# Contraction rows of the chunk-state (kv) matmuls in the gated linear attention phase

A Trainium2 kernel in raw Bass, reviewed for correctness before it was run.

## The reference

~~~python
import jax, jax.numpy as jnp
from jax import lax
import numpy as np
D_MODEL = 1024
BATCH = 1
SEQ = 512
DEPTH = 2
CTX_LEN = 256
GRID_W = 64
N_POOL_GROUPS = 4
POOL_GROUP = 128
POOL_WIDTH = N_POOL_GROUPS * POOL_GROUP
POOL_WINDOWS = (2, 4, 8, 16)
GLA_HEADS = 4
GLA_DK = 64
GLA_DV = 128
GLA_KW = GLA_HEADS * GLA_DK
GLA_VW = GLA_HEADS * GLA_DV
GATE_RANK = 16
GATE_TAU = 16.0
CHUNK = 64
D_FF = 2816
N_MOD = 9
EPS = 1e-6
OFF_K = 0
OFF_V = OFF_K + GLA_KW
OFF_AF = OFF_V + GLA_VW
OFF_AB = OFF_AF + GATE_RANK
OFF_Q = OFF_AB + GATE_RANK
OFF_R = OFF_Q + GLA_KW
OFF_POOL = OFF_R + GLA_VW
OFF_GP = OFF_POOL + POOL_WIDTH
OFF_GG = OFF_GP + D_MODEL
IN_COLS = OFF_GG + D_MODEL
kernel_name = "hybrid_pool_gla_macaron_dit"
def rmsnorm(x, w):
    xf = x.astype(jnp.float32)
    y = xf * lax.rsqrt(jnp.mean(xf * xf, axis=-1, keepdims=True) + EPS)
    return (y * w.astype(jnp.float32)).astype(x.dtype)
def modulate(x, w, shift, scale):
    return rmsnorm(x, w) * (1 + scale) + shift
def modulation(cond, w_mod, b_mod):
    m = jax.nn.silu(cond) @ w_mod + b_mod
    return jnp.split(m, N_MOD, axis=-1)
def swiglu(h, w_up, w_down):
    a, b = jnp.split(h @ w_up, 2, axis=-1)
    return (jax.nn.silu(a) * b) @ w_down
def box_mean(u, w, axis):
    n = u.shape[axis]
    cs = jnp.cumsum(u.astype(jnp.float32), axis=axis)
    pad = [(0, 0)] * u.ndim
    pad[axis] = (1, 0)
    cs = jnp.pad(cs, pad)
    t = jnp.arange(n)
    lo = jnp.clip(t - w // 2, 0, n)
    hi = jnp.clip(t + w // 2, 0, n)
    s = jnp.take(cs, hi, axis=axis) - jnp.take(cs, lo, axis=axis)
    shape = [1] * u.ndim
    shape[axis] = n
    cnt = (hi - lo).astype(jnp.float32).reshape(shape)
    return (s / cnt).astype(u.dtype)
def pool_mix(u, grid, pool_w, pool_scale):
    B, L, _ = u.shape
    outs = []
    for gi, w in enumerate(POOL_WINDOWS):
        ug = u[..., gi * POOL_GROUP:(gi + 1) * POOL_GROUP]
        if grid:
            rows = L // GRID_W
            ugr = ug.reshape(B, rows, GRID_W, POOL_GROUP)
            m = box_mean(box_mean(ugr, w, 1), w, 2).reshape(B, L, POOL_GROUP)
        else:
            m = box_mean(ug, w, 1)
        outs.append(m - ug)
    p = jnp.stack(outs, axis=2)
    y = jnp.einsum('blgp,gpq->blgq', p, pool_w).reshape(B, L, POOL_WIDTH)
    return y * pool_scale
def to_heads(t, d):
    B, L, _ = t.shape
    return t.reshape(B, L, GLA_HEADS, d).transpose(0, 2, 1, 3)
def log_forget(a_low, w_up, b):
    return jax.nn.log_sigmoid((a_low @ w_up + b).astype(jnp.float32)) / GATE_TAU
def gla_kvg(proj, lp):
    k = to_heads(proj[..., OFF_K:OFF_V], GLA_DK)
    v = to_heads(proj[..., OFF_V:OFF_AF], GLA_DV)
    g_f = to_heads(log_forget(proj[..., OFF_AF:OFF_AB], lp['w_af_up'], lp['b_af']), GLA_DK)
    g_b = to_heads(log_forget(proj[..., OFF_AB:OFF_Q], lp['w_ab_up'], lp['b_ab']), GLA_DK)
    return k, v, g_f, g_b
def flip_seq(t):
    return jnp.flip(t, axis=2)
def gla_chunked(q, k, v, g, s0, inclusive):
    f32 = jnp.float32
    B, H, L, dk = q.shape
    dv = v.shape[-1]
    n = L // CHUNK
    qc = q.astype(f32).reshape(B, H, n, CHUNK, dk)
    kc = k.astype(f32).reshape(B, H, n, CHUNK, dk)
    vc = v.astype(f32).reshape(B, H, n, CHUNK, dv)
    b = jnp.cumsum(g.astype(f32).reshape(B, H, n, CHUNK, dk), axis=3)
    b_last = b[:, :, :, -1:, :]
    q_t = qc * jnp.exp(b)
    k_t = kc * jnp.exp(-b)
    k_end = kc * jnp.exp(b_last - b)
    mask = jnp.tril(jnp.ones((CHUNK, CHUNK), bool), 0 if inclusive else -1)
    att = jnp.where(mask, jnp.einsum('bhncd,bhnmd->bhncm', q_t, k_t), 0.0)
    o = jnp.einsum('bhncm,bhnme->bhnce', att, vc)
    kv = jnp.einsum('bhncd,bhnce->bhnde', k_end, vc)
    decay = jnp.exp(b_last[:, :, :, 0, :])
    def step(s, inp):
        kv_n, dec_n = inp
        return s * dec_n[..., None] + kv_n, s
    _, s_prev = lax.scan(step, s0.astype(f32), (jnp.moveaxis(kv, 2, 0), jnp.moveaxis(decay, 2, 0)))
    s_prev = jnp.moveaxis(s_prev, 0, 2)
    o = o + jnp.einsum('bhncd,bhnde->bhnce', q_t, s_prev)
    return o.reshape(B, H, L, dv).astype(v.dtype)
def gla_final_state(k, v, g):
    f32 = jnp.float32
    b = jnp.cumsum(g.astype(f32), axis=2)
    dec = jnp.exp(b[:, :, -1:, :] - b)
    return jnp.einsum('bhld,bhle->bhde', k.astype(f32) * dec, v.astype(f32))
def context_states(proj, lp):
    k, v, g_f, g_b = gla_kvg(proj, lp)
    s_f = gla_final_state(k, v, g_f)
    s_b = gla_final_state(flip_seq(k), flip_seq(v), flip_seq(g_b))
    return s_f, s_b
def gla_branch(proj, s_f0, s_b0, lp):
    k, v, g_f, g_b = gla_kvg(proj, lp)
    q = to_heads(proj[..., OFF_Q:OFF_R], GLA_DK) * (GLA_DK ** -0.5)
    o_f = gla_chunked(q, k, v, g_f, s_f0, True)
    o_b = flip_seq(gla_chunked(flip_seq(q), flip_seq(k), flip_seq(v), flip_seq(g_b), s_b0, False))
    o = rmsnorm(o_f + o_b, lp['gla_norm_w'])
    B, H, L, _ = o.shape
    o = o.transpose(0, 2, 1, 3).reshape(B, L, GLA_VW)
    return o * jax.nn.silu(proj[..., OFF_R:OFF_POOL])
def token_mixer(h, grid, s_f0, s_b0, lp):
    proj = h @ lp['w_in']
    y_gla = gla_branch(proj, s_f0, s_b0, lp) @ lp['w_br_gla']
    y_pool = pool_mix(proj[..., OFF_POOL:OFF_GP], grid, lp['pool_w'], lp['pool_scale']) @ lp['w_br_pool']
    merged = jax.nn.sigmoid(proj[..., OFF_GP:OFF_GG]) * y_pool + jax.nn.sigmoid(proj[..., OFF_GG:IN_COLS]) * y_gla
    return merged @ lp['w_out'], proj
def setup_inputs(seed: int = 0) -> dict:
    key = jax.random.key(seed)
    ks = jax.random.split(key, 24)
    f32 = jnp.float32
    L = DEPTH
    def nrm(k, shape, fan):
        return jax.random.normal(k, shape, f32) * (fan ** -0.5)
    def near_one(k, shape):
        return 1.0 + 0.02 * jax.random.normal(k, shape, f32)
    def small(k, shape, s):
        return s * jax.random.normal(k, shape, f32)
    return {
        "x": jax.random.normal(ks[0], (BATCH, SEQ, D_MODEL), f32),
        "c": jax.random.normal(ks[1], (BATCH, D_MODEL), f32),
        "ctx": jax.random.normal(ks[2], (BATCH, CTX_LEN, D_MODEL), f32),
        "c_ctx": jax.random.normal(ks[3], (D_MODEL,), f32),
        "w_mod": nrm(ks[4], (L, D_MODEL, N_MOD * D_MODEL), D_MODEL),
        "b_mod": small(ks[5], (L, N_MOD * D_MODEL), 0.02),
        "norm_w": near_one(ks[6], (L, 3, D_MODEL)),
        "ffn1_up": nrm(ks[7], (L, D_MODEL, 2 * D_FF), D_MODEL),
        "ffn1_down": nrm(ks[8], (L, D_FF, D_MODEL), D_FF),
        "w_in": nrm(ks[9], (L, D_MODEL, IN_COLS), D_MODEL),
        "w_af_up": nrm(ks[10], (L, GATE_RANK, GLA_KW), GATE_RANK),
        "b_af": small(ks[11], (L, GLA_KW), 0.1),
        "w_ab_up": nrm(ks[12], (L, GATE_RANK, GLA_KW), GATE_RANK),
        "b_ab": small(ks[13], (L, GLA_KW), 0.1),
        "gla_norm_w": near_one(ks[14], (L, GLA_DV)),
        "pool_w": nrm(ks[15], (L, N_POOL_GROUPS, POOL_GROUP, POOL_GROUP), POOL_GROUP),
        "pool_scale": near_one(ks[16], (L, POOL_WIDTH)),
        "w_br_pool": nrm(ks[17], (L, POOL_WIDTH, D_MODEL), POOL_WIDTH),
        "w_br_gla": nrm(ks[18], (L, GLA_VW, D_MODEL), GLA_VW),
        "w_out": nrm(ks[19], (L, D_MODEL, D_MODEL), D_MODEL),
        "ffn2_up": nrm(ks[20], (L, D_MODEL, 2 * D_FF), D_MODEL),
        "ffn2_down": nrm(ks[21], (L, D_FF, D_MODEL), D_FF),
        "final_norm_w": near_one(ks[22], (D_MODEL,)),
    }
def reference(x, c, ctx, c_ctx, w_mod, b_mod, norm_w, ffn1_up, ffn1_down, w_in, w_af_up, b_af,
              w_ab_up, b_ab, gla_norm_w, pool_w, pool_scale, w_br_pool, w_br_gla, w_out,
              ffn2_up, ffn2_down, final_norm_w):
    B = x.shape[0]
    zero_state = jnp.zeros((B, GLA_HEADS, GLA_DK, GLA_DV), jnp.float32)
    for l in range(DEPTH):
        last = l == DEPTH - 1
        lp = {
            'w_in': w_in[l], 'w_af_up': w_af_up[l], 'b_af': b_af[l], 'w_ab_up': w_ab_up[l],
            'b_ab': b_ab[l], 'gla_norm_w': gla_norm_w[l], 'pool_w': pool_w[l],
            'pool_scale': pool_scale[l], 'w_br_pool': w_br_pool[l], 'w_br_gla': w_br_gla[l],
            'w_out': w_out[l],
        }
        nw = norm_w[l]
        sh1, sc1, g1, sh2, sc2, g2, sh3, sc3, g3 = modulation(c[:, None, :], w_mod[l], b_mod[l])
        ch1, cs1, cg1, ch2, cs2, cg2, ch3, cs3, cg3 = modulation(c_ctx[None, None, :], w_mod[l], b_mod[l])
        x = x + 0.5 * g1 * swiglu(modulate(x, nw[0], sh1, sc1), ffn1_up[l], ffn1_down[l])
        ctx = ctx + 0.5 * cg1 * swiglu(modulate(ctx, nw[0], ch1, cs1), ffn1_up[l], ffn1_down[l])
        hc = modulate(ctx, nw[1], ch2, cs2)
        if last:
            s_f, s_b = context_states(hc @ w_in[l][:, :OFF_Q], lp)
        else:
            yc, projc = token_mixer(hc, False, zero_state, zero_state, lp)
            s_f, s_b = context_states(projc, lp)
            ctx = ctx + cg2 * yc
            ctx = ctx + 0.5 * cg3 * swiglu(modulate(ctx, nw[2], ch3, cs3), ffn2_up[l], ffn2_down[l])
        yx, _ = token_mixer(modulate(x, nw[1], sh2, sc2), True, s_f, s_b, lp)
        x = x + g2 * yx
        x = x + 0.5 * g3 * swiglu(modulate(x, nw[2], sh3, sc3), ffn2_up[l], ffn2_down[l])
    return rmsnorm(x, final_norm_w)
_drawn_inputs = setup_inputs
def setup_inputs(seed=0):
    import zlib
    import numpy as np
    out = dict(_drawn_inputs(seed))
    spreads = {}
    factors = {'b_af': 3.124, 'b_ab': 3.597, 'gla_norm_w': 8.0, 'pool_scale': 6.014, 'final_norm_w': 2.82}
    for name, (base, spread) in spreads.items():
        noise = np.random.default_rng([zlib.crc32(name.encode()), seed]).standard_normal(out[name].shape)
        drawn = base * np.exp(spread * noise) if base else spread * noise
        out[name] = __import__('jax').numpy.asarray(drawn.astype(out[name].dtype))
    for name, factor in factors.items():
        out[name] = (out[name] * factor).astype(out[name].dtype)
    return out
~~~

## The kernel before

This version passed the check below.

Parts that the change does not touch are left out, as marked.

~~~python
from contextlib import ExitStack
import numpy as np
import concourse.bass as bass
from concourse import mybir
P = 128
D = 1024
SEQ = 512
CTX = 256
NT = SEQ + CTX
DEPTH = 2
GRID_W = 64
GRID_H = SEQ // GRID_W
WINDOWS = (2, 4, 8, 16)
HEADS = 4
DK = 64
DV = 128
KW = HEADS * DK
VW = HEADS * DV
RANK = 16
TAU = 16.0
CHUNK = 64
D_FF = 2816
N_MOD = 9
EPS = 1e-6
POOLW = 512
OFF_K = 0
OFF_V = OFF_K + KW
OFF_AF = OFF_V + VW
OFF_Q = OFF_AF + 2 * RANK
OFF_R = OFF_Q + KW
OFF_POOL = OFF_R + VW
OFF_GP = OFF_POOL + POOLW
OFF_GG = OFF_GP + D
DC = D // P
NCH = NT // CHUNK
NBLK = NT // P
XBLK = SEQ // P
MODC = N_MOD * DC
MODJ = MODC // 2
START_JOBS = 2 * DC // 2
THIRDS = ((0, 8), (8, 8), (16, 6))
SQ_ADDED = DC - 2
FIRST_BANKS = (4, 0, 1, 2)
POOL_REC = GRID_H + GRID_W
POOL_PAD = GRID_H * (GRID_W + 8)
# ... lines 46 to 48 left out
ALU = mybir.AluOpType
ACT = mybir.ActivationFunctionType
ds = bass.ds
ROW_BMOD, ROW_NORM = 0, MODC
ROW_BAF = ROW_NORM + 3 * DC
ROW_BAB = ROW_BAF + 2
ROW_GN = ROW_BAB + 2
ROW_PS = ROW_GN + 1
ROW_X1 = ROW_PS + 4
ROW_X2 = ROW_X1 + DC
ROWS = (ROW_X2 + DC, ROW_X2)
BOTH = ((0, SEQ), (SEQ, CTX))
LATENT = ((0, SEQ),)
# ... lines 62 to 96 left out
PROJ_JOBS = {2: [("z", 0)], 3: [("z", 1)], 4: [("z", 2)], 5: [("z", 3)],
             6: [("vt", 0), ("vt", 1)], 7: [("vt", 2), ("vt", 3)] + [("pw", g) for g in range(4)]}
MISC = 12
FWD = [*range(SEQ // CHUNK, NCH), *range(SEQ // CHUNK)]
BWD = [*range(NCH - 1, SEQ // CHUNK - 1, -1), *range(SEQ // CHUNK - 1, -1, -1)]
# ... lines 102 to 109 left out
def build(nc, t):
    plan = make_plan()
    ctx = ExitStack()
    def sem(name):
        return ctx.enter_context(nc.semaphore(name))
    def sb(name, shape, dt=F32):
        return ctx.enter_context(nc.sbuf_tensor(name, shape, dt))
# ... lines 117 to 131 left out
    class Layout:
        def __init__(self):
            self.stack, self.n = ExitStack(), 0
        def __call__(self, name, shape, dt=F32):
            return self.stack.enter_context(nc.sbuf_tensor(name, shape, dt))
# ... lines 137 to 169 left out
    kq = lay("kq", [P, 4, NT])
    vt = lay("vt", [P, NBLK, VW])
    rsil = lay("rsil", [P, 4, NT])
    bsum = lay("bsum", [P, 4, NT])
# ... lines 174 to 187 left out
    kt = lay("kt", [P, 2, NT])
    kpad = lay("kpad", [P, 2, NBLK, 2, P])
    states = lay("states", [P, 2, NCH, DV])
    lay.skip(6, "pad_gla")
    lay.skip(48 + 24, "pad_gla2")
# ... lines 193 to 208 left out
    ps = ctx.enter_context(nc.psum_tensor("ps", [P, 8 * 512], F32))
    def bank(b, c0=0, n=512):
        return ps[:, 512 * b + c0:512 * b + c0 + n]
    def pair_ps(b, s, part, rows=P):
# ... lines 213 to 227 left out
    set_up = sem("set_up")
    vec_t = sem("vec_t")
    vec_ready = sem("vec_ready")
    cond_ready = sem("cond_ready")
    xt_ready = sem("xt_ready")
    xt_used = sem("xt_used")
    mod_loaded = [sem(f"mod_loaded{i}") for i in range(2)]
    first_loaded = [sem(f"first_loaded{i}") for i in range(START_JOBS)]
    first_row = sem("first_row")
    first_t = sem("first_t")
    mod_step = sem("mod_step")
    mod_sum = sem("mod_sum")
    mod_done = sem("mod_done")
    sq_ready = sem("sq_ready")
    sq_used = sem("sq_used")
    var_ready = sem("var_ready")
    std_ready = sem("std_ready")
    rec_ready = sem("rec_ready")
    bc_ready = sem("bc_ready")
    ht_ready = sem("ht_ready")
    hhi_ready = sem("hhi_ready")
    h_ready = sem("h_ready")
    pooled = sem("pooled")
    misc_ready = sem("misc_ready")
    misc_free = sem("misc_free")
    z_abs = sem("z_abs")
    z_log = sem("z_log")
    yp_hi = sem("yp_hi")
    b_ready = sem("b_ready")
    gla_zero = sem("gla_zero")
    d_ready = sem("d_ready")
    eend_ready = sem("eend_ready")
    e_ready = sem("e_ready")
    prep_ready = sem("prep_ready")
    kend_ready = sem("kend_ready")
    kend_t = sem("kend_t")
    kpad_ready = sem("kpad_ready")
    kv_ready = sem("kv_ready")
    kv_used = sem("kv_used")
    s_ready = sem("s_ready")
    att_ready = sem("att_ready")
    o_ready = sem("o_ready")
    o_used = sem("o_used")
    osq_ready = sem("osq_ready")
    ovar_ready = sem("ovar_ready")
    ostd_ready = sem("ostd_ready")
    orec_ready = sem("orec_ready")
    obc_ready = sem("obc_ready")
    oscaled = sem("oscaled")
    oy_ready = sem("oy_ready")
    yghi_ready = sem("yghi_ready")
    yg_ready = sem("yg_ready")
    merge_ready = sem("merge_ready")
    out_t = sem("out_t")
    out_row = sem("out_row")
    stored = sem("stored")
    pool_step = sem("pool_step")
    dve_step = sem("dve_step")
    act_step = sem("act_step")
    def repeat(eng, start, end, first, body):
        if first and start < end:
            body(start)
            start += 1
        if end - start == 1:
            body(start)
        elif end > start:
            with eng.Fori(start, end) as i:
                body(i)
    def segments(ph):
        if ph is plan[-1]:
            return [(a, a + 1, False) for a in range(ph["pairs"] // 2)]
        j0 = 1 if ph is plan[0] else 0
        j = j0 + ph["jobs"] // 2
        return [(a, b, w) for a, b, w in ((0, j0, False), (j0, j, True), (j, ph["pairs"] // 2, False)) if a < b]
    def at_least(eng, s, value):
        if not isinstance(value, int) or value > 0:
            eng.wait_ge(s, value)
    def first_mod_columns(j):
        n = START_JOBS - 2
        return first_mod[:, j] if j < n else modraw[:, j - n]
    def first_mod_ps(j):
        b = FIRST_BANKS[j // 2]
        return ps[0:2, 512 * b + 2 * P * (j % 2):512 * b + 2 * P * (j % 2 + 1)]
    class Steps:
        def __init__(self, eng, s):
            self.eng, self.s, self.n = eng, s, 0
        def link(self, ins):
            self.n += 1
            ins.then_inc(self.s, 1)
            self.eng.wait_ge(self.s, self.n)
    def last_norm_out(ph):
        return (ph["kind"] == "down" and ph["third"] == 2) or ph["kind"] == "out"
    norm_of = {}
    for n_, ph_ in enumerate([p for p in plan if last_norm_out(p)]):
        norm_of[(ph_["layer"], ph_["kind"], ph_["ffn"])] = n_ + 1
    def m_base(l, ffn, third=0):
        hidden = sum(n for _, n in THIRDS)
        return hidden * (2 * l + ffn) + DC * (l + ffn) + sum(n for _, n in THIRDS[:third])
    def m_base_merge(l):
        return m_base(l, 1) - DC
    def h_base(a):
        return 2 * DC * a - DC * max(0, a - (4 * DEPTH - 2))
    def follows_norm(ph):
        return ph["kind"] in ("proj", "gates") or (ph["kind"] == "up" and ph["third"] == 0)
    def second_unit(ph):
        unit = ph["unit"] + 1
        return unit, unit % 4, unit % 2
    def is_split_ahead(ph, i, h, s):
        return follows_norm(ph) and isinstance(i, int) and i == h == 0 and s == 1
    def peeled(ph, a):
        return (a == 0 and follows_norm(ph)) or (a == 1 and ph is plan[0])
    def proj_tensor(pe, l, u0, p0, unit_products, first_pair):
        unit, misc = u0, MISC * l
        for n, units in enumerate(proj_pairs()):
            pair = p0 + n
            pe.wait_ge(pair_free, pair - 1)
            if n == 0:
                first_pair(unit, pair % 2, BOTH, h_base(4 * l + 1))
                unit += 2
                continue
            for s, (what, _, _, _) in enumerate(units):
                outs = [(pt, pair_ps(pair % 2, s, pt)) for pt in parts_of("proj", l, what)]
                mm = unit_products(unit, unit % 2, DC, hhi, hlo, outs, None)
                mm.then_inc(w_used, 1)
                unit += 1
            for job, g in PROJ_JOBS.get(n, []):
                at_least(pe, misc_free, misc)
                if job == "z":
                    pr, d = g // 2, g % 2
                    pe.wait_ge(pair_free, p0 + 2)
                    pe.wait_ge(s_mix, 16 * 5 * (l + 1))
                    for t0, c in BOTH:
                        mm = nc.tensor.matmul(ps[:, 3072 + t0:3072 + t0 + c],
                                              wup[0:2 * RANK, d, pr * P:(pr + 1) * P],
                                              alow[0:2 * RANK, t0:t0 + c], start=True, stop=True)
                elif job == "vt":
                    pe.wait_ge(pair_free, p0 + (6, 7)[g // 2])
                    for b in range(NBLK):
                        mm = nc.tensor.transpose(bank(6, b * P, P), vf[:, g % 2, b * P:(b + 1) * P], ident[:])
                else:
                    pe.wait_ge(pooled, 4 * l + g + 1)
                    for t0, c in parts_of("proj", l, "u"):
                        mm = nc.tensor.matmul(ps[:, 3072 + t0:3072 + t0 + c], poolw[:, g, :],
                                              u[:, g, t0:t0 + c], start=True, stop=True)
                mm.then_inc(misc_ready, 1)
                misc += 1
    def blocks(l):
        return NBLK if l < DEPTH - 1 else XBLK
    def o_before(l, pr):
        return 2 * sum(blocks(i) for i in range(l)) + pr * blocks(l)
    KV_STEPS = NCH - 1
    def gla_tensor(pe, l, p0):
        pe.wait_ge(pair_free, p0 + 9)
        pe.wait_ge(misc_free, MISC * (l + 1))
        def transpose_kend(pr, d):
            pe.wait_ge(kend_ready, 4 * l + 2 * pr + d + 1)
            if pr and d:
                pe.wait_ge(kpad_ready, 4 * l + 3)
            for b in range(NBLK):
                mm = nc.tensor.transpose(kend_bank(pr, d, b * P, P), ex[:, d, 2, b * P:(b + 1) * P], ident[:])
            mm.then_inc(kend_t, 1)
        for d in range(2):
            transpose_kend(0, d)
        for pr in range(2):
            ob, nb, kv0 = o_before(l, pr), blocks(l), (2 * l + pr) * KV_STEPS
            def scores(b):
                at_least(pe, att_ready, ob + b - 1)
                for d in range(2):
                    mm = nc.tensor.matmul(bank(6 + b % 2, d * 2 * P, 2 * P), kt[:, d, b * P:(b + 1) * P],
                                          qbd[:, d, :, b * P:(b + 1) * P], start=True, stop=True)
                mm.then_inc(s_ready, 1)
            def kv_products(s):
                at_least(pe, kv_used, kv0 + s - 1)
                for d, order in enumerate((FWD, BWD)):
                    c = order[s]
                    mm = nc.tensor.matmul(bank(4 + s % 2, d * 2 * P, 2 * P), kpad[:, d, c // 2, c % 2, :],
                                          vt[:, c // 2, 2 * pr * DV:2 * (pr + 1) * DV], start=True, stop=True)
                mm.then_inc(kv_ready, 1)
            pe.wait_ge(kpad_ready, 4 * l + 2 * pr + 2)
            for s in range(KV_STEPS):
                if s == 3:
                    pe.wait_ge(prep_ready, 4 * l + 2 * pr + 2)
                    pe.wait_ge(gla_zero, 2 * (l + 1))
                    scores(0)
                    scores(1)
                kv_products(s)
            pe.wait_ge(kv_used, kv0 + KV_STEPS)
            for b in range(nb):
                pe.wait_ge(att_ready, ob + b + 1)
                at_least(pe, o_used, ob + b - 1)
                o = bank(b % 2, 0, 2 * P)
                terms = [(o[:, h * P:(h + 1) * P], vt[:, b, (2 * pr + h) * DV:(2 * pr + h + 1) * DV],
                          att[:, b % 2, h * P:(h + 1) * P]) for h in range(2)]
                for half in range(2):
                    c = 2 * b + half
                    for d, order in enumerate((FWD, BWD)):
                        if c != order[0]:
                            terms.append((o.rearrange("p (h c) -> p h c", h=2)[:, :, half * CHUNK:(half + 1) * CHUNK],
                                          states[:, d, c, :],
                                          qbd[:, d, :, c * CHUNK:(c + 1) * CHUNK]))
                for n, (out, lhsT, rhs) in enumerate(terms):
                    mm = nc.tensor.matmul(out, lhsT, rhs, start=(n == 0), stop=(n == len(terms) - 1),
                                          skip_group_check=True)
                mm.then_inc(o_ready, 1)
                if b + 2 < nb:
                    scores(b + 2)
                if pr == 0 and b in (1, 2):
                    transpose_kend(1, b - 1)
        for h in range(HEADS):
            pe.wait_ge(osq_ready, 4 * l + h + 1)
            for b in range(nb):
                mm = nc.tensor.matmul(bank(7, h * NBLK + b, 1), osq[:, h, b * P:(b + 1) * P], ones[:, 0:1],
                                      start=True, stop=True)
        mm.then_inc(ovar_ready, 1)
    def kend_bank(pr, d, c0, n):
        return bank(2 * d if pr == 0 else 2, c0, n)
    def onorm_ps(h, buf):
        c = 3072 if h in (0, 3) else 1536 * (1 - buf) + NT * (h - 1)
        return ps[:, c:c + NT]
    def onorm_tensor(pe, l, buf, heads):
        pe.wait_ge(orec_ready, l + 1)
        for h in heads:
            if h == 3:
                pe.wait_ge(oy_ready, 4 * l + 1)
            for b in range(blocks(l)):
                mm = nc.tensor.transpose(onorm_ps(h, buf)[:, b * P:(b + 1) * P],
                                         tok[:, h * NBLK + b:h * NBLK + b + 1].to_broadcast([P, P]), ident[:])
            mm.then_inc(obc_ready, 1)
    def w_load_count(unit, slot4):
        return 4 * unit + (16 - 4 * slot4)
    def proj_scalar(act, steps, l, u0, p0, split_hi):
        unit, misc = u0, MISC * l
        for n, units in enumerate(proj_pairs()):
            for s in range(1 if n else 2, len(units) + 1):
                split_hi(unit + s, (unit + s) % 4, (unit + s) % 2)
            unit += len(units)
            buf, what = (p0 + n) % 2, units[0][0]
            parts = parts_of("proj", l, what)
            if what in "akur":
                act.wait_ge(w_used, unit)
                act.wait_ge(pair_free, p0 + n)
                for s, (_, _, m, idx) in enumerate(units):
                    for pt in parts:
                        t0, c = pt
                        dst = {"a": alow[0:m, t0:t0 + c], "k": kq[:, idx % 4, t0:t0 + c], "u": u[:, idx % 4, t0:t0 + c],
                               "r": rsil[:, idx % 4, t0:t0 + c]}[what]
                        ins = nc.scalar.activation(dst, pair_ps(buf, s, pt, m), ACT.Silu if what == "r" else ACT.Copy)
                ins.then_inc(pair_free, 1)
            for job, g in PROJ_JOBS.get(n, []):
                misc += 1
                if job == "z":
                    pr, d = g // 2, g % 2
                    row = (ROW_BAF, ROW_BAB)[d] + pr
                    act.wait_ge(misc_ready, misc)
                    at_least(act, b_ready, 4 * l + g)
                    nc.scalar.activation(z[:, 0, :], ps[:, 3072:3072 + NT], ACT.Abs,
                                         bias=vecs[:, l, row:row + 1]).then_inc(z_abs, 1)
                    act.wait_ge(z_abs, 4 * l + g + 1)
                    steps.link(nc.scalar.activation(z[:, 0, :], z[:, 0, :], ACT.Exp, scale=-1.0))
                    nc.scalar.activation(z[:, 0, :], z[:, 0, :], ACT.Ln, bias=1.0).then_inc(z_log, 1)
                elif job == "pw":
                    act.wait_ge(misc_ready, misc)
                    act.wait_ge(misc_free, MISC * l + 8)
                    c = sum(pt[1] for pt in parts_of("proj", l, "u"))
                    nc.scalar.activation(yphi[:, g * NT:g * NT + c], ps[:, 3072:3072 + c], ACT.Copy,
                                         scale=vecs[:, l, ROW_PS + g:ROW_PS + g + 1]).then_inc(yp_hi, 1)
    def gla_scalar(act, steps, l, hi_chunk, split_gates):
        nb = blocks(l)
        c = nb * P
        def exponentials(pr):
            if pr:
                act.wait_ge(prep_ready, 4 * l + 2)
            for d in range(2):
                b = bsum[:, 2 * pr + d, :]
                end = b.rearrange("p (n c) -> p n c", c=CHUNK)[:, :, (CHUNK - 1, 0)[d]]
                act.wait_ge(d_ready, 4 * l + 2 * pr + d + 1)
                nc.scalar.activation(ex[:, d, 2, :], ex[:, d, 2, :], ACT.Exp, scale=1.0 / TAU).then_inc(eend_ready, 1)
            for d in range(2):
                b = bsum[:, 2 * pr + d, :]
                end = b.rearrange("p (n c) -> p n c", c=CHUNK)[:, :, (CHUNK - 1, 0)[d]]
                nc.scalar.activation(ex[:, d, 1, :], b, ACT.Exp, scale=-1.0 / TAU)
                nc.scalar.activation(ex[:, d, 0, :], b, ACT.Exp, scale=1.0 / TAU)
                if pr and d == 0:
                    act.wait_ge(kv_used, (2 * l + 1) * KV_STEPS)
                nc.scalar.activation(dec[:, d, :], end, ACT.Exp, scale=1.0 / TAU).then_inc(e_ready, 1)
        def pad_kend(pr, d):
            act.wait_ge(kend_t, 4 * l + 2 * pr + d + 1)
            src = kend_bank(pr, d, 0, NT).rearrange("p (b n) -> p b n", b=NBLK)
            nc.scalar.activation(kpad[0:CHUNK, d, :, 0, :], src[0:CHUNK], ACT.Copy)
            nc.scalar.activation(kpad[CHUNK:P, d, :, 1, :], src[CHUNK:P], ACT.Copy).then_inc(kpad_ready, 1)
        def square_outputs(pr):
            act.wait_ge(o_used, o_before(l, pr) + nb)
            for h in (2 * pr, 2 * pr + 1):
                nc.scalar.activation(osq[:, h, 0:c], bsum[:, h, 0:c], ACT.Square).then_inc(osq_ready, 1)
        exponentials(0)
        act.wait_ge(gla_zero, 2 * l + 1)
        for d in range(2):
            pad_kend(0, d)
        exponentials(1)
        for pr in range(2):
            ob = o_before(l, pr)
            if pr:
                act.wait_ge(prep_ready, 4 * l + 4)
                act.wait_ge(kend_t, 4 * l + 4)
                square_outputs(0)
            for b in range(nb):
                act.wait_ge(o_ready, ob + b + 1)
                nc.scalar.activation(bsum[:, 2 * pr:2 * pr + 2, b * P:(b + 1) * P],
                                     bank(b % 2, 0, 2 * P).rearrange("p (h n) -> p h n", h=2),
                                     ACT.Copy).then_inc(o_used, 1)
                if pr == 0 and b in (1, 2):
                    pad_kend(1, b - 1)
        square_outputs(1)
        split_gates()
        for i in range(DC * len(parts_of("gates", l))):
            hi_chunk(i)
            if i == 4:
                act.wait_ge(ovar_ready, l + 1)
                src = bank(7, 0, HEADS * NBLK).rearrange("p (h b) -> p h b", h=HEADS)[:, :, 0:nb]
                nc.scalar.activation(tok[:].rearrange("p (h b) -> p h b", h=HEADS)[:, :, 0:nb], src, ACT.Sqrt,
                                     bias=eps[:, 0:1], scale=1.0 / DV).then_inc(ostd_ready, 1)
        for h in range(HEADS):
            act.wait_ge(oy_ready, 4 * l + h + 1)
            nc.scalar.activation(yghi[:, h * NT:h * NT + c], bsum[:, h, 0:c], ACT.Copy).then_inc(yghi_ready, 1)
    def mod_needed(l, blocks_of_d):
        return l * MODJ + blocks_of_d * DC // 2
    def proj_vector(dve, steps, l, u0, p0, split_lo):
        nc.vector.memset(wup[:], 0.0).then_inc(set_up, 1)
        unit, misc = u0, MISC * l
        for n, units in enumerate(proj_pairs()):
            for s in range(1 if n else 2, len(units) + 1):
                split_lo(unit + s, (unit + s) % 4, (unit + s) % 2)
            unit += len(units)
            buf, what = (p0 + n) % 2, units[0][0]
            def read_out():
                dve.wait_ge(w_used, unit)
                dve.wait_ge(pair_free, p0 + n)
                if what == "v":
                    at_least(dve, misc_ready, MISC * l + 4 + units[0][3])
                for s, (_, _, m, idx) in enumerate(units):
                    for pt in parts_of("proj", l, what):
                        t0, c = pt
                        dst = kq[:, 2 + idx % 2, t0:t0 + c] if what == "q" else vf[:, s, t0:t0 + c]
                        ins = nc.vector.tensor_scalar(dst, pair_ps(buf, s, pt), DK ** -0.5 if what == "q" else 1.0,
                                                      None, ALU.mult)
                ins.then_inc(pair_free, 1)
            if what == "q" or (what == "v" and n not in PROJ_JOBS):
                read_out()
            for job, g in PROJ_JOBS.get(n, []):
                misc += 1
                if job == "z":
                    pr, d = g // 2, g % 2
# ... lines 580 to 591 left out
                    else:
                        steps.link(nc.vector.tensor_tensor_scan(z[:, 2, :], reset[:], z[:, 1, :], 0.0, ALU.mult, ALU.add))
                        zc = z[:, 2, :].rearrange("p (n c) -> p n c", c=CHUNK)
                        steps.link(nc.vector.tensor_tensor(
                            z[:, 0, :].rearrange("p (n c) -> p n c", c=CHUNK),
                            zc[:, :, CHUNK - 1:CHUNK].to_broadcast([P, NCH, CHUNK]), zc, ALU.subtract))
                        nc.vector.tensor_tensor(bsum[:, g, :], z[:, 0, :], z[:, 1, :], ALU.add).then_inc(b_ready, 1)
                elif job == "vt":
                    dve.wait_ge(misc_ready, misc)
                    nc.vector.tensor_copy(vt[:, :, g * DV:(g + 1) * DV],
                                          bank(6, 0, NT).rearrange("p (b n) -> p b n", b=NBLK)).then_inc(misc_free, 1)
                else:
                    c = sum(pt[1] for pt in parts_of("proj", l, "u"))
# ... lines 605 to 611 left out
    def gla_vector(dve, steps, l, u0, h_steps, split_gates):
        nb = blocks(l)
        c = nb * P
        def to_end(pr):
            at_least(dve, kend_t, 4 * l + 2 * pr)
            for d in range(2):
                b = bsum[:, 2 * pr + d, :].rearrange("p (n c) -> p n c", c=CHUNK)
                e = (CHUNK - 1, 0)[d]
                nc.vector.tensor_tensor(ex[:, d, 2, :].rearrange("p (n c) -> p n c", c=CHUNK),
                                        b[:, :, e:e + 1].to_broadcast([P, NCH, CHUNK]), b,
                                        ALU.subtract).then_inc(d_ready, 1)
        def scale_kend(pr):
# ... lines 624 to 626 left out
        def scale_qk(pr):
            for d in range(2):
                dve.wait_ge(e_ready, 4 * l + 2 * pr + d + 1)
                nc.vector.tensor_tensor(kt[:, d, :], kq[:, pr, :], ex[:, d, 1, :], ALU.mult)
                for h in range(2):
                    r = slice(h * DK, (h + 1) * DK)
                    ins = nc.vector.tensor_tensor(qbd[r, d, h, 0:c], kq[r, 2 + pr, 0:c], ex[r, d, 0, 0:c], ALU.mult)
                ins.then_inc(prep_ready, 1)
# ... lines 635 to 640 left out
        for pr in range(2):
            ob, kv0 = o_before(l, pr), (2 * l + pr) * KV_STEPS
            def mask_scores(b):
                dve.wait_ge(s_ready, ob + b + 1)
                at_least(dve, o_ready, ob + b - 1)
                steps.link(nc.vector.copy_predicated(att[:, b % 2, :], masks[:, 0, :], bank(6 + b % 2, 0, 2 * P)))
                nc.vector.copy_predicated(att[:, b % 2, :], masks[:, 1, :],
                                          bank(6 + b % 2, 2 * P, 2 * P)).then_inc(att_ready, 1)
            for s in range(KV_STEPS):
                if s in (2, 4):
# ... lines 651 to 654 left out
                for d, order in enumerate((FWD, BWD)):
                    ch, nxt = order[s], order[s + 1]
                    for h in range(2):
                        r = slice(h * DK, (h + 1) * DK)
                        kv = ps[r, 512 * (4 + s % 2) + d * 2 * P + h * DV:512 * (4 + s % 2) + d * 2 * P + (h + 1) * DV]
                        if s == 0:
                            ins = nc.vector.tensor_copy(states[r, d, nxt, :], kv)
# ... lines 662 to 698 left out
    with ctx:
        block = ctx.enter_context(nc.Block())
        @block.sync
        def _(sp):
# ... lines 703 to 775 left out
            sp.wait_ge(stored, 16 * XBLK)
        @block.tensor
        def _(pe):
            def unit_products(unit, slot, kk, hi, lo, outs, chunk_wait):
                pe.wait_ge(hi_split, unit + 1)
                for k in range(kk):
                    if chunk_wait is not None:
                        pe.wait_ge(chunk_wait[0], chunk_wait[1] + k)
                    for a in (hi, lo):
                        for (t0, n), o in outs:
                            nc.tensor.matmul(o, whi[:, slot, k, :], a[:, k * NT + t0:k * NT + t0 + n],
                                             start=(k == 0 and a is hi), stop=False)
                pe.wait_ge(lo_split, unit + 1)
                for k in range(kk):
                    for (t0, n), o in outs:
                        mm = nc.tensor.matmul(o, wlo[:, slot, k, :], hi[:, k * NT + t0:k * NT + t0 + n],
                                              start=False, stop=k == kk - 1)
                return mm
            def first_pair(unit, buf, parts, base, between=lambda n_pt: None):
                pe.wait_ge(lo_split, unit + 2)
                for n_pt, pt in enumerate(parts):
# ... lines 797 to 800 left out
                    for k, s in order:
                        pe.wait_ge(h_ready, base + n_pt * DC + k + 1)
                        for w, a in ((whi, hhi), (whi, hlo), (wlo, hhi)):
                            mm = nc.tensor.matmul(
                                pair_ps(buf, s, pt), w[:, (unit + s) % 2, k, :], a[:, k * NT + t0:k * NT + t0 + n],
                                start=(k == 0 and w is whi and a is hhi and (t0 == 0 or s == 0)),
                                stop=(k == DC - 1 and w is wlo and (t0 == 0 or s == 1)),
                                skip_group_check=True)
                        if n_pt == len(parts) - 1 and k == DC - 1:
                            mm.then_inc(w_used, 1)
                    between(n_pt)
            def norm_sum(n, parts):
# ... lines 813 to 816 left out
                for j in range(SQ_ADDED - 1, DC):
                    if j >= SQ_ADDED:
                        pe.wait_ge(sq_ready, DC * n + j + 1)
                    for b in range(nb):
                        src = (ssq if j < SQ_ADDED else sq[:, j % 2])[:, b * P:(b + 1) * P]
                        mm = nc.tensor.matmul(bank(7, 256 + b, 1), src, ones[:, 0:1], start=(j < SQ_ADDED and b == 0),
                                              stop=(j == DC - 1 and b == nb - 1), skip_group_check=True)
                mm.then_inc(var_ready, 1)
                if n:
# ... lines 826 to 828 left out
                for b in range(nb):
                    mm = nc.tensor.transpose(bank(6, b * P, P), tok[:, b:b + 1].to_broadcast([P, P]), ident[:])
                mm.then_inc(bc_ready, 1)
            def mod_sums(job, buf):
                pe.wait_ge(mod_step, DC * 2 * (job + 1 - START_JOBS))
                for c in range(2):
                    for h in range(2):
                        mm = nc.tensor.matmul(bank(6, 2 * c + h, 1), macc[:, buf, c, h * P:(h + 1) * P],
                                              ones[:, 0:1], start=True, stop=True)
                mm.then_inc(mod_sum, 1)
            pe.wait_ge(s_const, 32)
            pe.wait_ge(s_rows, 16 * 15)
            for l in range(DEPTH):
                mm = nc.tensor.transpose(bank(7, l * P, ROWS[l]), vrow[0:ROWS[l], l, :], ident[0:ROWS[l], 0:ROWS[l]])
            mm.then_inc(vec_t, 1)
            for q in s_x:
                pe.wait_ge(q, 16)
            for j in range(DC):
                at_least(pe, xt_used, j - 1)
                for b in range(NBLK):
                    mm = nc.tensor.transpose(bank(2 * (j % 2), b * P, P), xrow[:, b, j * P:(j + 1) * P], ident[:])
                mm.then_inc(xt_ready, 1)
            pe.wait_ge(set_up, 1)
            def transpose_first_mod(i):
                pe.wait_ge(first_row, i + 1)
                for b in range(4 * i, 4 * i + 4):
                    mm = nc.tensor.transpose(bank(5, 2 * b, 2), mod_row[0:2, b * P:(b + 1) * P], ident[0:2, 0:2])
                mm.then_inc(first_t, 1)
            pe.wait_ge(cond_ready, 1)
            both = cond[:].rearrange("p (c k) -> p k c", c=2)
            for j in range(START_JOBS):
# ... lines 860 to 864 left out
                for k in range(DC):
                    mm = nc.tensor.matmul(first_mod_ps(j), both[:, k, :], first_mod_columns(j)[:, k, :],
                                          start=(k == 0), stop=(k == DC - 1))
                mm.then_inc(mod_sum, 1)
# ... lines 869 to 925 left out
            for j in range(DC):
                pe.wait_ge(ht_ready, h_base(4 * DEPTH) + j + 1)
                at_least(pe, out_row, j - 1)
                for b in range(XBLK):
                    mm = nc.tensor.transpose(bank(j % 2, b * P, P), htmp[:, j % 2, b * P:(b + 1) * P], ident[:])
                mm.then_inc(out_t, 1)
        @block.scalar
        def _(act):
# ... lines 934 to 950 left out
            def root(nb):
                nc.scalar.activation(tok[:, 0:nb], bank(7, 256, nb), ACT.Sqrt, bias=eps[:, 0:1],
                                     scale=1.0 / D).then_inc(std_ready, 1)
            def hi_chunk(i, a, l, which, parts, tmp):
# ... lines 955 to 969 left out
            for j in range(DC):
                act.wait_ge(xt_ready, j + 1)
                nc.scalar.activation(x[:, j * NT:(j + 1) * NT], bank(2 * (j % 2), 0, NT), ACT.Copy).then_inc(xt_used, 1)
                act.wait_ge(xt_used, j + 1)
                squares(0, j, BOTH)
# ... lines 975 to 1038 left out
            for j in range(DC):
                act.wait_ge(out_t, j + 1)
                nc.scalar.activation(orow[:, :, j * P:(j + 1) * P], bank(j % 2).rearrange("p (b n) -> p b n", b=XBLK),
                                     ACT.Copy).then_inc(out_row, 1)
        @block.vector
        def _(dve):
# ... lines 1045 to 1065 left out
            def mod_finish(job, layer):
                dve.wait_ge(mod_sum, job + 1)
                for c in range(2):
                    ins = nc.vector.tensor_tensor(
                        modv[:, ds(c * DEPTH * MODC + 2 * job, 2)], bank(6, 2 * c, 2),
                        vecs[:, layer, ds(ROW_BMOD + 2 * (job - layer * MODJ), 2)], ALU.add)
                ins.then_inc(mod_done, 1)
            def reciprocals(n, nb):
                dve.wait_ge(std_ready, n + 1)
                nc.vector.reciprocal(tok[:, 0:nb], tok[:, 0:nb]).then_inc(rec_ready, 1)
                dve.wait_ge(bc_ready, n + 1)
            def norm_apply(a, nxt, which, tmp, new=True):
                l, parts = nxt["layer"], phase_parts(nxt)
                c = sum(pt[1] for pt in parts)
                if new and a == 0:
# ... lines 1081 to 1090 left out
                    for e in range(2):
                        ins = nc.vector.tensor_tensor(
                            modv[:, e * DEPTH * MODC:e * DEPTH * MODC + n],
                            bank(5, 0, 2 * n).rearrange("p (n c) -> p n c", c=2)[:, :, e],
                            vecs[:, 0, ROW_BMOD:ROW_BMOD + n], ALU.add)
                    ins.then_inc(mod_done, START_JOBS)
# ... lines 1097 to 1144 left out
            for l in range(DEPTH):
                ins = nc.vector.tensor_copy(vecs[:, l, 0:ROWS[l]], bank(7, l * P, ROWS[l]))
            ins.then_inc(vec_ready, 1)
            dve.wait_ge(cond_ready, 1)
# ... lines 1149 to 1238 left out
        def _(pool):
# ... lines 1240 to 1312 left out
            for ph in plan:
                l, kind, u0, p0 = ph["layer"], ph["kind"], ph["unit"], ph["pair"]
                if kind == "proj":
# ... lines 1316 to 1318 left out
                    pool.wait_ge(w_used, u0 + ph["units"])
                    steps.link(nc.gpsimd.memset(kpad[CHUNK:P, :, :, 0, :], 0.0))
                    nc.gpsimd.memset(kpad[0:CHUNK, :, :, 1, :], 0.0).then_inc(gla_zero, 1)
                    pool.wait_ge(gla_zero, 2 * l + 1)
                    steps.link(nc.gpsimd.memset(qbd[DK:P, :, 0, :], 0.0))
# ... lines 1324 to 1337 left out
_INS = ["x", "c", "ctx", "c_ctx", "w_mod", "b_mod", "norm_w", "ffn1_up", "ffn1_down", "w_in", "w_af_up", "b_af",
        "w_ab_up", "b_ab", "gla_norm_w", "pool_w", "pool_scale", "w_br_pool", "w_br_gla", "w_out",
        "ffn2_up", "ffn2_down", "final_norm_w"]
def constants():
    source, target = np.arange(P)[:, None], np.arange(P)[None, :]
    same = source // CHUNK == target // CHUNK
    forward, backward = same & (source <= target), same & (source > target)
    mask = np.concatenate([forward, forward, backward, backward], axis=1).astype(np.float32)
# ... lines 1346 to 1349 left out
    return {
        "const_ident": np.eye(P, dtype=np.float32),
        "const_mask": mask,
        "const_reset": (np.arange(NT) % CHUNK != 0).astype(np.float32),
        "const_pool": np.array(recs, np.float32),
    }
def kernel(**inputs):
# ... lines 1357 to 1362 left out
    for name, a in named.items():
        arrays[f"in_{name}"] = a
        t[name] = nc.dram_tensor(f"in_{name}", a.shape, mybir.dt.from_np(a.dtype), kind="ExternalInput").ap()
    t["out"] = nc.dram_tensor("out_dram", (1, SEQ, D), F32, kind="ExternalOutput").ap()
# ... lines 1367 to 1370 left out
~~~

## The change

Each chunk-state product contracts over 64 tokens, but the matmul ran over all 128 partitions with the other half of `kpad` held at zero. The change slices both operands to the 64 partitions that hold the chunk, `r = slice(c % 2 * CHUNK, (c % 2 + 1) * CHUNK)`. The products are the same, the zero half is no longer read, and the forward and backward products of a step occupy different halves of the PE array. Semaphores, PSUM placement and the vector-side recurrence stay as they were.

~~~diff
--- before.py
+++ after.py
@@ -399,10 +399,11 @@
             def kv_products(s):
                 at_least(pe, kv_used, kv0 + s - 1)
                 for d, order in enumerate((FWD, BWD)):
                     c = order[s]
-                    mm = nc.tensor.matmul(bank(4 + s % 2, d * 2 * P, 2 * P), kpad[:, d, c // 2, c % 2, :],
-                                          vt[:, c // 2, 2 * pr * DV:2 * (pr + 1) * DV], start=True, stop=True)
+                    r = slice(c % 2 * CHUNK, (c % 2 + 1) * CHUNK)
+                    mm = nc.tensor.matmul(bank(4 + s % 2, d * 2 * P, 2 * P), kpad[r, d, c // 2, c % 2, :],
+                                          vt[r, c // 2, 2 * pr * DV:2 * (pr + 1) * DV], start=True, stop=True)
                 mm.then_inc(kv_ready, 1)
             pe.wait_ge(kpad_ready, 4 * l + 2 * pr + 2)
             for s in range(KV_STEPS):
                 if s == 3:
~~~

## The check

The check is the build for the chip, then a run in the instruction-level simulator with its race detector on. The run must end, and the outputs must be finite and agree with the reference within bounds. The ways it can end:

A. it passes
B. a data race: two accesses to the same memory (SBUF, PSUM or DRAM) that nothing orders, a PSUM bank conflict among them
C. a semaphore race: a wait that different increments can meet, or an increment or clear that is not ordered with a wait and can change what the wait sees
D. deadlock or hang: instructions wait on each other for ever, whether the build finds the cycle, the simulator stops, or the run times out
E. NaN or inf turns up in an output or on the way
F. wrong values: finite, but they differ from the reference by more than the check allows
G. a read of memory that was never written or still holds another tile's data, or an access out of bounds
H. the build refuses the kernel: no space, an operand or instruction that the hardware rules do not allow, or a check of the builder such as low-precision accumulation
I. the chip stops the program with an error

## The review, before the run

**Values and indices.** `pad_kend` writes `kpad[0:CHUNK, d, :, 0, :]` from rows 0-63 and `kpad[CHUNK:P, d, :, 1, :]` from rows 64-127. For `c % 2 == 0` the live rows are 0-63, and for 1 they are 64-127. `r` selects exactly these, and `vt[r, c // 2, ...]` takes the same tokens. Only zero products are dropped, so the sums are unchanged.

**Shapes.** lhsT is [64, 128], rhs is [64, 256] and the output is [128, 256] fp32, half a bank. Both operands start at the same partition, 0 or 64, which are legal row-tile positions. A builder refusal looks unlikely.

**Reads of SBUF.** These are a strict subset of the old reads. `pe.wait_ge(kpad_ready, 4 * l + 2 * pr + 2)` still covers the ScalarE copies. The memsets behind `gla_zero` still run, though this product no longer needs the zeros. There is no new uninitialised read or SBUF race.

**Semaphores.** `KV_STEPS` is 11, and each step raises `kv_ready` once, on the d=1 matmul. `at_least(pe, kv_used, kv0 + s - 1)` still frees bank `4 + s % 2` from step s-2. Matmuls complete in program order, so the single increment also covers d=0. No count moved.

**Other users of banks 4 and 5.** `kend_bank` spans banks 0-1 and 2-3, `scores` uses 6 and 7, and the outputs use 0 and 1. The vector reads of banks 4 and 5 stay ordered by `kv_ready` and `kv_used`.

**Accumulation bits.** Both products are `start=True, stop=True` on disjoint columns and nothing accumulates afterwards. Clearing the bank's bits twice does no harm.

**PE against PE in one bank: the place that deserves the least trust.** Previously both matmuls of a step used all 128 rows, so they shared every row group and followed one another through the array. Now each uses half of the rows. The chunk indices for s = 0..10 are:
- FWD: 8, 9, 10, 11, 0, 1, 2, 3, 4, 5, 6.
- BWD: 11, 10, 9, 8, 7, 6, 5, 4, 3, 2, 1.

The parities differ at every step. At s=0, d=0 takes rows 0-63 (chunk 8) and d=1 takes rows 64-127 (chunk 11). At s=1 they swap. This holds for all 11 steps, both head pairs and both layers, which makes 44 pairs.

Both matmuls of a pair target `bank(4 + s % 2, d * 2 * P, 2 * P)`. That is one bank, columns 0-255 and 256-511, on all four quadrants. Nothing stands between them: the only wait precedes the `for d` loop.

The Trainium skill's TensorE page says matmuls on distinct row groups overlap, starting about 4 ns apart. Its PSUM page says different row tiles must not write one bank at the same time and that software must keep them apart. It reports a collision error for such writes into one bank and quadrant at four or more fp32 columns. Here there are 256 columns. Disjoint columns do not help, because the conflict is per bank and quadrant.

The zero-padded `kpad` and its memsets fit a design that kept these products at full contraction height, which avoids this overlap. Separate banks for the two directions, or a semaphore wait between the two matmuls, would also remove it.

The remaining doubt is whether the race detector models row-tile concurrency within TensorE or treats the engine as serial. If it treats the engine as serial, the values are right and the run passes.

**Numerics and liveness.** Dropping exact zeros changes no rounding that matters, and no wait was added, so wrong values or a hang are unlikely.

Chances: A 31%, B 56%, C 1%, D 1%, E 1%, F 2%, G 1%, H 4%, I 3%.

Forecast: B

## The result

The version failed with a data race.

~~~text
PsumBankConflict: PSUM bank conflict (core 0): PE WRITE(ps) and the earlier PE WRITE(ps) both use PSUM bank 4, partitions 0-31, and nothing orders them: the earlier instruction is PE instruction #4343 and engine PE is only synchronized with PE instructions through #4342. PSUM collision: two Tensor Engine matmuls from different row tiles (stationary operands at SBUF partitions 0 and 64, tiling mode 64x128) write the same PSUM bank quadrant (partitions 0-127 and 0-127) without ordering. The PE array runs different row tiles of one tiling mode concurrently; on trn2 this is NRT error 1004 (PSUM_COLLISION) at 4 or more fp32 columns per matmul and silently wrong sums at 1-2 columns. Order the two with a semaphore wait, or put them on different banks. (neuron-cc's scheduler fences such pairs, in a pass concourse does not run; Tile serializes the accesses to each PSUM bank.)
Prior Instruction I-4884 :  PE Matmult wait:S[kpad_ready]>=2 out=[dt.float32@ps_set+2048:[[4096, 128], [1, 256]]] in=[dt.float32@vt_set+2048:[[3072, 64], [1, 256]], dt.float32@kpad_set+1024:[[3072, 64], [1, 128]]] start_tensor_calc=True stop_tensor_calc=True tile_size=(64, 128) tile_position=(0, 0) 
Current Instruction I-4885 :  PE Matmult out=[dt.float32@ps_set+2304:[[4096, 128], [1, 256]]] in=[dt.float32@vt_set+199168:[[3072, 64], [1, 256]], dt.float32@kpad_set+199552:[[3072, 64], [1, 128]]] start_tensor_calc=True stop_tensor_calc=True tile_size=(64, 128) tile_position=(64, 0)  update:S[kv_ready]++1
~~~

## Why

The fault comes from the row slice in `kv_products` together with an unchanged PSUM address. `r = slice(c % 2 * CHUNK, (c % 2 + 1) * CHUNK)` makes each product start at SBUF partition 0 or 64, according to the parity of its chunk. Both directions of a step still write `bank(4 + s % 2, d * 2 * P, 2 * P)`, which is one bank and all 128 partitions. Only the columns differ.

In the version before, both matmuls contracted over all 128 partitions. They shared every row of the array, so they were not different row tiles. That version passed.

The chunk pair of a step always has opposite parity. `FWD` gives 8, 9, 10, 11, 0, 1, ..., 6 and `BWD` gives 11, 10, 9, 8, 7, 6, ..., 1. The sum is 19 for the first four steps and 7 for the other seven, so it is always odd. Every one of the 11 steps therefore pairs a tile at partition 0 with one at partition 64 in one bank.

The message can be traced to a trip.
- The earlier instruction carries `wait:S[kpad_ready]>=2`, which is `4 * l + 2 * pr + 2` for l=0, pr=0.
- It writes `ps_set+2048`, which is 4 · 512, the start of bank 4. It reads `vt_set+2048`, which is block 4 (4 · 512), and `kpad_set+1024`, which is d=0, block 4, half 0. That is chunk 8.
- The current one writes `ps_set+2304`, which is bank 4, column 256. Its `vt` offset 199168 is 64 · 3072 + 2560, so partition 64, block 5. Its `kpad` offset 199552 is 64 · 3072 + 1536 + 1280 + 128, so d=1, block 5, half 1. That is chunk 11.

This is s=0, the first step of the first head pair of layer 0. At s=0 `at_least` emits no wait, because kv0 + s - 1 is -1. The only wait stands before the first matmul. The second prints no wait, only `update:S[kv_ready]++1`. PE is therefore known to be past #4342 but not past #4343, the d=0 matmul.

The waits on `kv_used` and the increments of `kv_ready` order one step against the step two later. They say nothing about the two matmuls inside a step. The values held in `kpad` and the values of the product have no part in the fault.

No repair is shown. The smallest is to restore the full-height operands `kpad[:, ...]` and `vt[:, ...]`. That is the version before, which passed. It is a cure, since the two matmuls are then no longer in different row tiles.

Two repairs would keep the slice, both not run. One gives the d=0 matmul an increment on its own semaphore and makes PE wait for it before the d=1 matmul. That orders the writes and gives up their overlap.

The other puts d=1 in banks 2 and 3, for example `4 - 2 * d + s % 2`, in `kv_products` and in the vector engine's `kv` address alike. On the printed lines those banks look free during these steps. The wait on `kpad_ready` covers ScalarE's reads of the `kend` banks, and `transpose_kend(1, ...)` comes only after the wait on `kv_used`. Lines left out might hold another user.

The run stopped at the first pair. It does not show whether anything later would also fail, or whether the output values would agree.

## On a chip

Yes, harm is to be expected: the Trainium skill's PSUM page reports that two TensorE writes from different row tiles of one tiling mode into one bank and quadrant raise error 1004 at four or more fp32 columns, and here each matmul writes 256. The tool message says the same of trn2. This kernel was not run on a chip.

## The review in hindsight

The forecast and its cause were right. The deciding step was to write out both chunk orders and see that "The parities differ at every step", then to set that beside the unchanged bank expression and the lack of any wait inside the `for d` loop. It also rejected the tempting excuse that disjoint columns keep the writes apart.

The doubt it left open was whether the race detector "models row-tile concurrency within TensorE". The kernel's code could not settle that; the message does. One looseness: it offered "Separate banks for the two directions" without naming banks. The printed lines point to banks 2 and 3, subject to the lines left out.

## What to carry to other kernels

When a change cuts a matmul's contraction to part of the partitions, note the start partition of each neighbouring matmul and the PSUM bank it writes. Matmuls in different row tiles can run at the same time, so check whether two that write one bank have a wait between them on the first one's completion; disjoint columns of one bank are not enough. Zero padding that looks wasteful may be what keeps two matmuls in the same row tile, so check the output banks before removing it.
